# A change to a kernel

A Trainium2 kernel in raw Bass. Each change is traced through the code before it is run; then its result is given, and at the end why.

## The inputs

From the reference program:

~~~python
D_MODEL = 1024
BATCH = 1
SEQ = 512
DEPTH = 1
MIX_WIDTH = D_MODEL
A_HEADS = 4
A_DV = MIX_WIDTH // 2 // A_HEADS
A_DK = A_DV // 2
B_HEADS = 4
B_DV = MIX_WIDTH // 2 // B_HEADS
B_DK = B_DV // 2
A_QK = A_HEADS * A_DK
A_V = A_HEADS * A_DV
B_QK = B_HEADS * B_DK
B_V = B_HEADS * B_DV
GLA_RANK = 16
GLA_GATE_TEMP = 16.0
CONV_W = 3
D_FF = 2816
CHUNK = 64
EPS = 1e-6
IN_WIDTHS = (2 * A_QK, A_V, A_V, 4 * A_HEADS, B_QK, B_QK, B_V, B_V, 2 * GLA_RANK)
IN_COLS = 2 * A_QK + A_V + A_V + 4 * A_HEADS + B_QK + B_QK + B_V + B_V + 2 * GLA_RANK
DEPTH_2 = 2
N_EVEN = (DEPTH_2 + 1) // 2
N_ODD = DEPTH_2 // 2
MEM_LEN = 256
XA_HEADS = 4
XA_HEAD_DIM = D_MODEL // XA_HEADS
POOL_W = D_MODEL // 2
POOL_WINDOWS = (2, 4, 8, 16)
N_POOL_GROUPS = len(POOL_WINDOWS)
POOL_GROUP = POOL_W // N_POOL_GROUPS
CONV_W_2 = D_MODEL // 2
CONV_K = 31
MLA_HEADS = 16
QK_NOPE = 64
QK_ROPE = 32
V_HEAD = 64
Q_LORA = 384
KV_LORA = 256
ROPE_THETA = 10000.0
Q_BLOCK = 128
FFN_CONV_K = 3
NEG = -1e30
def setup_inputs(seed=0):
    out = dict(first_inputs(seed))
    for name, value in second_inputs(seed + 1).items():
        if name != "x":
            out[name + "_2"] = value
    return out
def setup_inputs(seed=0):
    import zlib
    import numpy as np
    out = dict(_drawn_inputs(seed))
    spreads = {}
    factors = {'mlstm_conv_b': 3.42,
     'gla_b': 8.0,
     'ffn_conv_b': 4.706,
     'norm_mix_g_2': 8.0,
     'norm_xa_g_2': 8.0,
     'norm_mem_g_2': 8.0,
     'norm_ffn_g_2': 8.0,
     'ffn_conv_b_2': 8.0,
     'pool_scale_2': 8.0,
     'conv_dw_b_2': 22.59,
     'conv_ln_g_2': 21.65,
     'conv_ln_b_2': 30.372,
     'mla_q_norm_g_2': 8.0,
     'mla_kv_norm_g_2': 8.0,
     'final_norm_g_2': 8.419}
    for name, (base, spread) in spreads.items():
        noise = np.random.default_rng([zlib.crc32(name.encode()), seed]).standard_normal(out[name].shape)
        drawn = base * np.exp(spread * noise) if base else spread * noise
        out[name] = __import__('jax').numpy.asarray(drawn.astype(out[name].dtype))
    for name, factor in factors.items():
        out[name] = (out[name] * factor).astype(out[name].dtype)
    return out
~~~

## The kernel

This version passes the check below. Parts that the changes do not touch are left out, as marked.

~~~python
import numpy as np
import concourse.bass as bass
from concourse import mybir
from contextlib import ExitStack
F32 = mybir.dt.float32
F32R = mybir.dt.float32r
I32 = mybir.dt.int32
ALU = mybir.AluOpType
ACT = mybir.ActivationFunctionType
AX = mybir.AxisListType
P = 128
S = 512
D = 1024
KD = D // P
NB = S // P
MEM = 256
# ... lines 17 to 22 stand in the diff
HALVES = (1, 2, 4, 8, 16, 32, 64)
POOL_WINDOWS = (2, 4, 8, 16)
CONV_K = 31
SUM_TAPS = {2: (1, 0), 3: (0, 0), 6: (1, 1), 9: (2, 0), 10: (3, 0), 12: (2, 1), 13: (3, 1), 15: (2, 2), 17: (3, 2),
            20: (3, 3)}
# ... lines 28 to 58 left out
for _i in range(3):
# ... lines 60 to 67 left out
    for _t, _c in enumerate(THIRDS):
# ... lines 69 to 74 left out
SEQ = []
# ... lines 76 to 95 left out
POS = {_key: _i for _i, _key in enumerate(SEQ)}
# ... lines 97 to 100 left out
TILES = [("lr_gates", 1), ("a_qk", (0,)), ("row_sum1", 1), ("col_sum1", 1), ("a_qk", (1,)), ("gate_cols", 1),
# ... lines 102 to 126 left out
for _i in range(3):
# ... lines 128 to 137 left out
    if _i == 2:
# ... lines 139 to 142 left out
        for _n in range(MLA_HEADS + 2):
            if _n < MLA_HEADS:
                TILES += [("score", range(3 * _n, 3 * _n + 3))]
            TILES += [("mla_v", {0: (4, 5), 1: (6,), 2: (7,)}.get(_n, ()))]
            if _n >= 3 and _n % 2:
                TILES += [("value", ((_n - 3) // 2,))]
            if 1 <= _n <= MLA_HEADS:
                TILES += [("turn", range(3 * _n - 3, 3 * _n))]
        TILES += [("mla_o", 8)]
# ... lines 152 to 155 left out
    if _i > 0:
        TILES += [(f"row_sum_x{_i - 1}", 1), (f"xq{_i - 1}", 8), (f"xatt{_i - 1}", 24), (f"xo{_i - 1}", 8)]
    TILES += [(f"row_sum_f{_i}", 1)]
    for _t, _c in enumerate(THIRDS):
        TILES += [(f"ff{_i}_gu{_t}", 2 * _c)]
        if (_i, _t) == (0, 0):
# ... lines 162 to 168 stand in the diff
    if _n not in TILE0:
        TILE0[_n] = _at
        _at += sum(len(_c) for _m, _c in TILES if _m == _n)
BANK, TURN, TILE_DONE = [0] * _at, [0] * _at, [None] * _at
_next, _uses, _others = 0, [0] * 8, 0
_count = {n: k for n, k, _ in UNITS}
for _n, _i in [(_n, _i) for _n, _c in TILES for _i in _c]:
    _t = TILE0[_n] + _i
    BANK[_t] = OWN_BANKS[_n][_i] if _n in OWN_BANKS else _next % 8
    _next = BANK[_t] + 1
    TURN[_t] = _uses[BANK[_t]]
    _uses[BANK[_t]] += 1
    if _n == "pc_out":
        TILE_DONE[_t] = ("unit", POS["pc_out", 3 + _i // 2 if _i < 6 else _i] + 1)
    elif _n in ("b_v", "q_pe") and _i < 3 or _n == "mla_v" and 4 <= _i < 7 or _n == "k_nope" and _i % 4 < 3 \
# ... lines 184 to 208 left out
POSTS = {"post0": ("w_out", (("norm_b", 2), ("w_out", 6))), "post1": ("ff0_d2", (("ff0_d2", 2), ("ff0_d2", 5)))}
# ... lines 210 to 212 left out
def program(nc, x_t, mem_t, positions, weights, pool_w, gla_w2, vecs, consts, masks, out):
    ctx = ExitStack()
    with ctx:
# ... lines 216 to 224 left out
        XT = at("XT", [P, KD, S])
# ... lines 226 to 229 left out
        actH = at("actH", [P, KD, S], F32R)
        actL = at("actL", [P, KD, S], F32R)
        mix_at = place[0]
        MIX = at("MIX", [P, KD, S])
        place[0] += 768
        raw = at("raw", [P, RING, UNIT])
        wH = at("wH", [P, RING, UNIT], F32R)
        wL = at("wL", [P, RING, UNIT], F32R)
# ... lines 238 to 243 left out
        rstd = at("rstd", [P, S])
        rcol = at("rcol", [P, NB])
        ssq = at("ssq", [P, S])
        sq = at("sq", [P, 2, S])
        lnb = at("lnb", [P, S])
# ... lines 249 to 358 left out
        def v(name, i=0):
            return VT[:, VEC[name] + i:VEC[name] + i + 1]
        def c(name, w=P):
            return CT[:, CONST[name]:CONST[name] + w]
        ident, ones, past, future = c("ident"), c("ones"), c("past"), c("future")
        upto, since, twice, neg_future = c("upto"), c("since"), c("twice"), c("neg_future")
        bank = [ctx.enter_context(nc.psum_tensor(f"bank{i}", [P, S], F32)) for i in range(8)]
        loaded = [sem(f"loaded{i}") for i in range(RING)]
        hi_split = sem("hi_split")
        split = sem("split")
        unit_done = sem("unit_done")
        tile_done = sem("tile_done")
# ... lines 371 to 377 left out
        rstd_ready = sem("rstd_ready")
        v_step, a_step = sem("v_step"), sem("a_step")
        out_done = sem("out_done")
        named = {}
        def sig(name):
            if name not in named:
                named[name] = sem(name)
            return named[name]
        def tile_wait(eng, n):
            kind, count = TILE_DONE[n]
            eng.wait_ge(unit_done if kind == "unit" else tile_done, count)
        def gone_wait(eng, n):
            eng.wait_ge(evacuated[BANK[n]], TURN[n] + 1)
        def free(ins, n):
            ins.then_inc(evacuated[BANK[n]], 1)
        def psum(n):
            return bank[BANK[n]]
        def walk(t, rows, first, dims):
            a = t[rows, 0, 0:1]
            return bass.AP(a.tensor, a.offset + first, [list(a.ap[0])] + [d for d in dims if d[1] > 1])
# ... lines 398 to 401 left out
        def seam_tile(norm, c_):
            return TILE0[SEAMS[norm]] + c_
        def seam_count(norm, c_):
            return KD * list(SEAMS).index(norm) + c_ + 1
# ... lines 406 to 432 left out
        def _(sp):
            def load(u, slot, w):
                sp.dma_start(raw[:, slot, 0:w], weights[u, :, 0:w]).then_inc(loaded[slot], 16)
            def exchange():
                for i in range(4):
                    gone_wait(sp, TILE0["a_qk"] + i)
# ... lines 439 to 442 left out
            def row_max(i):
                h, d = i // 2, i % 2
                if i == 1:
                    sp.wait_ge(sig("rows_ready"), 1)
                if i > 3:
                    sp.wait_ge(sig("max_used"), i - 3)
# ... lines 449 to 451 left out
            for u0, n, w, kind, ahead in runs:
# ... lines 453 to 455 left out
                while i0 < n and (u0 + i0 < RING or (n - i0) % RING or u0 + i0 <= POS["b_r", 0]):
                    for i in ahead_of.get(u0 + i0, ()):
                        row_max(i)
                    if u0 + i0 >= RING:
                        sp.wait_ge(split, u0 + i0 - RING + 1)
                    if u0 + i0 < 3:
                        for c_ in ((0,), (1,), range(2, KD))[u0 + i0]:
                            sp.dma_start(XT[:, c_, :], x_t[c_ * P:c_ * P + P, :]).then_inc(x_in[c_], 16)
                    load(u0 + i0 + ahead, (u0 + i0) % RING, w)
                    if u0 + i0 == 2:
                        sp.dma_start(CT[:, :], consts).then_inc(tables_in, 16)
                        sp.dma_start(W2[:, :, :], gla_w2).then_inc(tables_in, 16)
                    if u0 + i0 == RING - 1:
                        sp.dma_start(MASK[:, :, :], masks).then_inc(sig("level_masks"), 16)
                    i0 += 1
                if i0 < n:
                    with sp.Fori(0, (n - i0) // RING) as i:
                        for j in range(RING):
# ... lines 474 to 480 stand in the diff
            pool.wait_ge(sig("zero_set"), 1)
            nothing = zero[:, 0:1]
            skipped, taken = [0], [0]
            def split_lead():
                pool.wait_ge(loaded[0], 16)
                src = raw[:, 0, 0:8 * 48].rearrange("p (k c) -> p k c", k=KD)
                hi, lo = (t[:, 0, 0:8 * 48].rearrange("p (k c) -> p k c", k=KD) for t in (wH, wL))
                parts = ((slice(0, 32), slice(16, 48)), (slice(32, 48), slice(0, 16)))
                for to, at_ in parts:
                    ins = nc.gpsimd.tensor_tensor(hi[:, :, to], src[:, :, at_],
                                                  nothing.unsqueeze(1).broadcast_to([P, KD, at_.stop - at_.start]), ALU.add)
                ins.then_inc(hi_split, 1)
                pool.wait_ge(hi_split, 1)
                for to, at_ in parts:
                    ins = nc.gpsimd.tensor_tensor(lo[:, :, to], src[:, :, at_], hi[:, :, to].bitcast(F32), ALU.subtract)
                ins.then_inc(split, 1)
            def split_unit(u, slot, turn, w):
# ... lines 498 to 501 left out
                nc.gpsimd.tensor_tensor(wL[:, slot, 0:w], raw[:, slot, 0:w], wH[:, slot, 0:w].bitcast(F32),
                                        ALU.subtract).then_inc(split, 1)
# ... lines 504 to 526 left out
            for u0, n, w, kind, _ in runs:
# ... lines 528 to 534 left out
                if u0 == POS["a_o", 0]:
                    for j in range(n):
                        slot = (u0 + j) % RING
                        pool.wait_ge(sig("memory_hi"), j + 1)
                        nc.gpsimd.tensor_tensor(wL[:, slot, 0:w], raw[:, slot, 0:w], wH[:, slot, 0:w].bitcast(F32),
                                                ALU.subtract).then_inc(split, 1)
# ... lines 541 to 545 left out
                if kind == "memory":
                    with pool.Fori(0, n // RING) as i:
                        for j in range(RING):
                            slot = (u0 + j) % RING
                            pool.wait_ge(sig("memory_hi"), i * RING + (taken[0] + j + 1))
                            nc.gpsimd.tensor_tensor(wL[:, slot, 0:w], raw[:, slot, 0:w],
                                                    wH[:, slot, 0:w].bitcast(F32), ALU.subtract).then_inc(split, 1)
                    skipped[0] += n
                    taken[0] += n
                    continue
                while i0 < n and (u0 + i0 < RING or (n - i0) % RING):
                    u = u0 + i0
                    if u >= RING:
                        pool.wait_ge(unit_done, u - RING + 1)
# ... lines 560 to 562 left out
                        split_unit(u, u % RING, u // RING, w)
                    i0 += 1
                if i0 < n:
                    with pool.Fori(0, (n - i0) // RING) as i:
                        for j in range(RING):
# ... lines 568 to 573 stand in the diff
            def claim(n):
                if TURN[n] > 0:
                    pe.wait_ge(evacuated[BANK[n]], TURN[n])
            def three(out_, aH, aL, bH, bL, first, last):
                mm(out_, aH, bH, start=first, stop=False)
                mm(out_, aH, bL, start=False, stop=False)
                return mm(out_, aL, bH, start=False, stop=last)
            def wait_hn(norm, k):
                pe.wait_ge(hn_ready, KD * NORM[norm] + k + 1)
            def project(name, bH, bL, kd=KD, cols=S, ready=None, after={}, lead=0, order=None, late=0):
                order = range(COUNT[name]) if order is None else order
                def part(i, k):
                    u, n = POS[name, i], TILE0[name] + i
                    if k == 0:
                        pe.wait_ge(split, u + 1)
                        claim(n)
                    cut = slice(k * P, k * P + P)
                    last = three(psum(n)[:, 0:cols], wH[:, u % RING, cut], wL[:, u % RING, cut],
                                 bH[:, k, :], bL[:, k, :], k == 0, k == kd - 1)
                    if k == kd - 1:
                        last.then_inc(unit_done, 1)
# ... lines 595 to 607 left out
            def project_natural(name, aH, aL, kd, blocks, tile0, u0, units, after={}):
                for i in range(units):
                    u = u0 + i
                    pe.wait_ge(split, u + 1)
                    ks = [k for k in (2 * i, 2 * i + 1) if k < kd]
                    for b in range(blocks):
# ... lines 614 to 617 left out
                        for k in ks:
                            cut = slice((k - 2 * i) * S, (k - 2 * i) * S + S)
                            last = three(psum(n)[:, :], aH[:, k, tok], aL[:, k, tok], wH[:, u % RING, cut],
                                         wL[:, u % RING, cut], k == 0, k == kd - 1)
                    last.then_inc(unit_done, 1)
                    if i in after:
                        after[i]()
            def row_sums(n, norm, cols=S):
                if norm in SEAMS:
                    gone_wait(pe, seam_tile(norm, KD - 1))
                else:
                    pe.wait_ge(sq_used, SQ_END[norm])
                claim(n)
                mm(psum(n)[:, 0:cols], ones, ssq[:, 0:cols], start=True, stop=True).then_inc(tile_done, 1)
            def col_sums(n, norm, blocks=NB):
                pe.wait_ge(sq_used, SQ_END[norm])
                claim(n)
                for b in range(blocks):
                    last = mm(psum(n)[:, b:b + 1], ssq[:, b * P:b * P + P], ones[:, 0:1], start=True, stop=True)
                last.then_inc(tile_done, 1)
            def memory_key(i):
                u, n = POS["mem_k0", i], key_tile(i)
                if i == 0:
                    wait_hn("mem0", KD - 1)
                pe.wait_ge(split, u + 1)
                if i > 3 or i % 2 == 0:
                    claim(n)
                to = psum(n)[:, MEM:2 * MEM] if i in (1, 3) else psum(n)[:, 0:MEM]
                for k in range(KD):
                    cut = slice(k * P, k * P + P)
# ... lines 648 to 653 stand in the diff
                        project(f"ff{f}_gu0", hnH, hnL, ready=lambda k: wait_hn(norm, k), lead=3 if f == 0 else 2,
# ... lines 655 to 660 stand in the diff
            def lead_in(k):
                u, n = POS["lr_gates", 0], TILE0["lr_gates"]
                if k == 0:
                    pe.wait_ge(split, u + 1)
                    claim(n)
                cut = slice(k * 48, k * 48 + 48)
                last = three(psum(n)[0:48, :], wH[:, u % RING, cut], wL[:, u % RING, cut], hnH[:, k, :], hnL[:, k, :],
                             k == 0, k == KD - 1)
                if k == KD - 1:
                    last.then_inc(unit_done, 1)
            def key_query(i, k):
                u, n = POS["a_qk", i], TILE0["a_qk"] + i
                if k == 0:
                    pe.wait_ge(split, u + 1)
                    claim(n)
                cut = slice(k * P, k * P + P)
                last = three(psum(n)[:, :], wH[:, u % RING, cut], wL[:, u % RING, cut], hnH[:, k, :], hnL[:, k, :],
                             k == 0, k == KD - 1)
                if k == KD - 1:
                    last.then_inc(unit_done, 1)
# ... lines 681 to 684 left out
            def gate_columns():
# ... lines 686 to 691 left out
                last.then_inc(tile_done, 1)
            def cumulate():
# ... lines 694 to 703 left out
                last.then_inc(tile_done, 1)
            def gate_rows():
                gone_wait(pe, TILE0["cum"])
                for i, src in enumerate((aN, bN)):
# ... lines 708 to 711 left out
                    last.then_inc(tile_done, 1)
# ... lines 713 to 729 left out
            def score_tiles(h):
# ... lines 731 to 733 left out
                for j in range(0, NB, 2):
# ... lines 735 to 737 left out
                    mm(psum(n)[:, :], qkA[rows, 2 + h // 2, j * P:j * P + P], qkA[rows, h // 2, :], start=True,
                       stop=True).then_inc(tile_done, 1)
# ... lines 740 to 759 left out
            def value_block(b):
# ... lines 761 to 763 left out
                for k in range(KD):
                    u = POS["b_v", k // 2]
                    pe.wait_ge(split, u + 1)
                    cut = slice(k % 2 * S, k % 2 * S + S)
# ... lines 768 to 805 left out
            def gate_half(name, i, half):
# ... lines 807 to 810 left out
                for k in range(4 * half, 4 * half + 4):
                    cut = slice(k * P, k * P + P)
# ... lines 813 to 982 left out
            def out_pairs(pairs, half, ks):
                for k in ks:
# ... lines 985 to 988 left out
                    for i in pairs:
# ... lines 990 to 992 left out
                        for q in range(2):
# ... lines 994 to 996 left out
                            cut = slice((4 * q + k) * P, (4 * q + k) * P + P)
# ... lines 998 to 1009 left out
            for m in (6, 7):
# ... lines 1011 to 1013 left out
                for k in range(KD):
                    cut = slice(k * P, k * P + P)
# ... lines 1016 to 1020 left out
            def latent(i, ks):
                u, n = POS["w_dq", i], TILE0["w_dq"] + i
                for k in ks:
# ... lines 1024 to 1026 left out
                    cut = slice(k * P, k * P + P)
# ... lines 1028 to 1031 left out
            def key_position(k):
# ... lines 1033 to 1036 left out
                cut = slice(k * 32, k * 32 + 32)
# ... lines 1038 to 1076 left out
            def contents(name, i, per, kd, c0):
                u = POS[name, i]
                pe.wait_ge(split, u + 1)
                for q in range(per):
                    n = TILE0[name] + per * i + q
                    claim(n)
                    for k in range(kd):
                        cut = slice((q * kd + k) * P, (q * kd + k) * P + P)
# ... lines 1085 to 1093 left out
            for b in range(NB):
                n, tok = TILE0["q_pe"] + b, slice(b * P, b * P + P)
                claim(n)
                for k in range(3):
                    u = POS["q_pe", k // 2]
                    pe.wait_ge(split, u + 1)
                    cut = slice(k % 2 * S, k % 2 * S + S)
                    last = three(psum(n)[:, :], cH[:, k, tok], cL[:, k, tok], wH[:, u % RING, cut],
                                 wL[:, u % RING, cut], k == 0, k == 2)
                    if b == NB - 1 and k > 0:
                        last.then_inc(unit_done, 1)
                if b < NB - 1:
                    last.then_inc(tile_done, 1)
# ... lines 1107 to 1118 left out
            def later_value(b):
                u, n = POS["mla_v", 1], TILE0["mla_v"] + 4 + b
                pe.wait_ge(split, u + 1)
                claim(n)
                tok = slice(b * P, b * P + P)
                for k in range(2):
                    cut = slice(k * S, k * S + S)
                    last = three(psum(n)[:, :], cH[:, 3 + k, tok], cL[:, 3 + k, tok], wH[:, u % RING, cut],
                                 wL[:, u % RING, cut], k == 0, k == 1)
                last.then_inc(unit_done if b == NB - 1 else tile_done, 1)
            def att_scores(h):
# ... lines 1130 to 1132 left out
                for t, b, c0, o in SCORE_AT:
# ... lines 1134 to 1139 left out
                    if o != 1:
                        last.then_inc(tile_done, 1)
            def att_turn(h):
                for t in range(3):
                    claim(TILE0["turn"] + 3 * h + t)
                for _, b, _, o in SCORE_AT:
                    pe.wait_ge(sig("m_probs"), 4 * h + o + 1)
                    for j in range(b + 1):
# ... lines 1148 to 1151 left out
                        if (b, j) in ((2, 2), (1, 0), (1, 1)):
                            last.then_inc(tile_done, 1)
            def att_values(pair):
# ... lines 1155 to 1160 left out
                for j in range(NB):
                    for i in range(2):
                        h = 2 * pair + i
                        last = mm(psum(n)[64 * i:64 * i + 64, j * P:], VL[:, j, h * 64:h * 64 + 64],
                                  PX2[:, h % 4, ROWS_AT[j]:ROWS_AT[j] + S - j * P], start=(j == 0), stop=(j == NB - 1))
                last.then_inc(tile_done, 1)
# ... lines 1167 to 1172 left out
                    att_values((i - 3) // 2)
                if 1 <= i <= MLA_HEADS:
                    att_turn(i - 1)
            oH_, oL_ = (oHL[:, :, :].rearrange("p (a two) s -> p a two s", two=2)[:, :, i, :] for i in range(2))
# ... lines 1177 to 1183 stand in the diff
            run = nc.scalar.activation
            def link(ins):
                step[0] += 1
                ins.then_inc(a_step, 1)
                act.wait_ge(a_step, step[0])
            def square(src, cols=S, dst=None):
                if dst is None:
                    if nsq[0] >= 2:
                        act.wait_ge(sq_used, nsq[0] - 1)
                    dst = sq[:, nsq[0] % 2, 0:cols]
                run(dst, src, ACT.Square).then_inc(sq_ready, 1)
                nsq[0] += 1
            def high(dst, src, gain):
                run(dst, src, ACT.Copy, scale=gain).then_inc(hi_ready, 1)
            def head_square(h):
                gone_wait(act, TILE0[f"o{h // 2}"] + h % 2)
                run(sq[:, h % 2, :], YB[:, h, :], ACT.Square).then_inc(sig("head_sq"), 1)
            def norm_chunk(norm, c_):
                act.wait_ge(sig("x_added"), seam_count(norm, c_))
                if norm != "final":
                    high(hnH[:, c_, :], XT[:, c_, :], v(norm, c_))
                run(psum(seam_tile(norm, c_))[:, :], XT[:, c_, :], ACT.Square).then_inc(sig("seam_sq"), 1)
            def inverse_root(n, dst, tmp, width, cols=S, signal=None, rows=P):
# ... lines 1207 to 1210 left out
                run(dst, tmp, ACT.Exp, scale=-0.5).then_inc(signal, 1)
            def row_root(n, width=D):
                inverse_root(n, rstd[:, :], lnb[:, :], width, signal=rstd_ready)
            def memory_high(i):
                u = MEMORY[i]
                act.wait_ge(loaded[u % RING], 16 * (u // RING + 1))
                act.wait_ge(unit_done, u - RING + 1)
                run(wH[:, u % RING, :], raw[:, u % RING, :], ACT.Copy).then_inc(sig("memory_hi"), 1)
# ... lines 1219 to 1222 left out
            def feed_forward(f):
                base = TILE0[f"row_sum_f{f}"]
                row_root(base)
                for t, chunks in enumerate(THIRDS):
                    for j in range(chunks):
                        q = sum(THIRDS[:t]) + j
                        i, s_ = f * NF + q, q % 2
# ... lines 1230 to 1233 left out
                        run(psum(n)[:, :], gpad[:, s_, mid:mid + S], ACT.Identity, bias=v(f"fconv_b{f}", q),
                            scale=v(f"fconv_w{f}", 3 * q + 1)).then_inc(sig("conv_mid"), 1)
                        act.wait_ge(sig("conv_done"), g + 1)
                        free(run(cva[:, s_, :], psum(n)[:, :], ACT.Gelu_apprx_tanh if f == 0 else ACT.Silu), n)
                        if j == 0 and t > 0:
                            act.wait_ge(unit_done, LAST[f"ff{f}_d{t - 1}"])
                        act.wait_ge(sig("hval_ready"), i + 1)
                        run(actH[:, j, :], psum(n + 1)[:, :], ACT.Copy).then_inc(sig("hid_hi"), 1)
# ... lines 1242 to 1256 left out
            for c_ in range(KD):
# ... lines 1258 to 1261 left out
                run(bank[3 + c_ % 2][:, :], XT[:, c_, :], ACT.Copy).then_inc(sig("x_copied"), 1)
# ... lines 1263 to 1266 left out
            def conv_middle(i):
                act.wait_ge(sig("qk_in"), i + 1)
                run(psum(TILE0["a_qk"] + i)[:, :], cpad[:, i % 2, 2:2 + S], ACT.Identity, bias=v("mconv_b", i),
                    scale=v("mconv_w", 3 * i + 1)).then_inc(sig("conv_mid"), 1)
# ... lines 1271 to 1290 left out
            free(run(guardC[:, :, :, :], psum(n)[:, 0:64].rearrange("p (d b h) -> p d b h", d=2, b=NB), ACT.Exp,
                     scale=-1.0), n)
            def first_values():
                act.wait_ge(sig("rcol_ready"), 1)
                for b in range(NB):
                    n = TILE0["a_v"] + b
                    tile_wait(act, n)
                    free(run(VA[:, b, :, 0:P], psum(n)[:, :].rearrange("p (h e) -> p h e", h=4), ACT.Copy,
                             scale=rcol[:, b:b + 1]), n)
# ... lines 1300 to 1450 left out
            def post_norm(post, next_norm):
                n, first = TILE0[post], KD * list(POSTS).index(post)
# ... lines 1453 to 1579 left out
            def cross_attention(l, next_norm):
# ... lines 1581 to 1595 left out
                for h in range(4):
                    for pair in range(2):
# ... lines 1598 to 1601 left out
                        for q in range(2):
                            last = run(EX[:, pair, q, :], psum(n)[:, q * MEM:q * MEM + MEM], ACT.Exp,
                                       bias=xst[:, pair, 2 + q:3 + q], scale=1.0 / 16,
# ... lines 1605 to 1689 left out
            def att_probs(h):
                for t, b, c0, o in SCORE_AT:
# ... lines 1692 to 1695 left out
                    last = run(EM[:, h % 2, b, 0:w], psum(n)[:, c0 * P:c0 * P + w], ACT.Exp,
                               bias=mst[:, h % 2, o:o + 1], scale=-1.0, accum_out=mst[:, h % 2, 4 + o:5 + o])
# ... lines 1698 to 1721 left out
                    if i >= 5:
                        tile_wait(act, TILE0["value"] + (i - 5) // 2)
                    att_rows(i - 1)
            for c_ in range(KD):
# ... lines 1726 to 1737 stand in the diff
            tt, ts, stt = nc.vector.tensor_tensor, nc.vector.tensor_scalar, nc.vector.scalar_tensor_tensor
            def link(ins):
                step[0] += 1
                ins.then_inc(v_step, 1)
                dve.wait_ge(v_step, step[0])
            def add_squares(first, cols=S, src=None):
                dve.wait_ge(sq_ready, nsq[0] + 1)
                s_ = sq[:, nsq[0] % 2, 0:cols] if src is None else src
                if first:
                    ins = nc.vector.tensor_copy(ssq[:, 0:cols], s_)
                else:
                    ins = tt(ssq[:, 0:cols], ssq[:, 0:cols], s_, ALU.add)
# ... lines 1750 to 1752 left out
            def low(dst, src, gain, hi):
                dve.wait_ge(hi_ready, nhn[0] + 1)
                stt(dst, src, gain, hi.bitcast(F32), ALU.mult, ALU.subtract).then_inc(hn_ready, 1)
                nhn[0] += 1
            def norm_chunk(norm, c_):
                n = seam_tile(norm, c_)
                if norm != "final":
                    low(hnL[:, c_, :], XT[:, c_, :], v(norm, c_), hnH[:, c_, :])
                dve.wait_ge(sig("seam_sq"), seam_count(norm, c_))
                if c_ == 0:
                    free(nc.vector.tensor_copy(ssq[:, :], psum(n)[:, :]), n)
                else:
                    free(tt(ssq[:, :], psum(n)[:, :], ssq[:, :], ALU.add), n)
                gone_wait(dve, n)
            def root_wait():
                nroot[0] += 1
                dve.wait_ge(rstd_ready, nroot[0])
            def scaled(dst, n, rows=slice(0, P)):
                tile_wait(dve, n)
                free(tt(dst, psum(n)[rows, :], rstd[rows, :], ALU.mult), n)
            def convolve(pad, acc, left, right, w, q):
                nconv[0] += 1
                dve.wait_ge(sig("conv_mid"), nconv[0])
                link(stt(acc, pad[:, left:left + S], v(w, 3 * q), acc, ALU.mult, ALU.add))
                stt(acc, pad[:, right:right + S], v(w, 3 * q + 2), acc, ALU.mult, ALU.add).then_inc(sig("conv_done"), 1)
            def memory_norm():
                dve.wait_ge(mem_in, 48)
                for c_ in range(KD):
                    add_squares(c_ == 0, MEM)
                dve.wait_ge(sig("mem_root"), 1)
                for c_ in range(KD):
# ... lines 1784 to 1789 stand in the diff
                for s_ in range(2):
                    nc.vector.memset(gpad[:, s_, 0:2], 0.0)
                    link(nc.vector.memset(gpad[:, s_, 2 + S:4 + S], 0.0))
                for t, chunks in enumerate(THIRDS):
                    for j in range(chunks):
                        q = sum(THIRDS[:t]) + j
                        i, s_ = f * NF + q, q % 2
                        n = TILE0[f"ff{f}_gu{t}"] + 2 * j
                        tile_wait(dve, n)
                        tt(gpad[:, s_, 2:2 + S], psum(n)[:, :], rstd[:, :], ALU.mult).then_inc(sig("gate_in"), 1)
                        tile_wait(dve, n + 1)
                        tt(psum(n + 1)[:, :], psum(n + 1)[:, :], rstd[:, :], ALU.mult)
                        convolve(gpad[:, s_, :], psum(n)[:, :], left, right, f"fconv_w{f}", q)
                        gone_wait(dve, n)
                        tt(psum(n + 1)[:, :], psum(n + 1)[:, :], cva[:, s_, :], ALU.mult).then_inc(sig("hval_ready"), 1)
# ... lines 1805 to 1810 stand in the diff
                            if m == 0:
                                memory_norm()
                            continue
                        tile_wait(dve, n)
                        if f == 0 and t == 1:
                            gone_wait(dve, TILE0["ff0_d0"] + m)
                        if f == 0 and t == 2:
                            tt(psum(n)[:, :], psum(n)[:, :], acc[:, m, :], ALU.add).then_inc(sig("post_sum"), 1)
                            if m > 0:
                                post_squares("ff0_d2", m - 1)
                            continue
                        if t == 2:
                            tt(acc[:, m, :], psum(n)[:, :], acc[:, m, :], ALU.add).then_inc(sig("x_added"), 1)
                        else:
                            free(tt(acc[:, m, :], psum(n)[:, :], acc[:, m, :], ALU.add), n)
# ... lines 1826 to 1844 left out
            def post_norm(post, gain, next_norm):
                first = KD * list(POSTS).index(post)
                root = psum(TILE0[post])[:, :]
                root_wait()
                for name, m in POSTS[post][1]:
                    gone_wait(dve, TILE0[name] + m)
                def new_low(c_):
                    dve.wait_ge(sig("x_copied_back"), first + c_ + 1)
# ... lines 1853 to 1857 left out
                for c_ in range(KD):
                    fresh = fresh_bank(post, c_)
                    if c_ < KD - 1:
                        dve.wait_ge(sig("post_copied"), (KD - 1) * (first // KD) + c_ + 1)
# ... lines 1862 to 1865 left out
                    tt(fresh, MIX[:, c_, :], root, ALU.mult).then_inc(sig("post_scaled"), 1)
                    dve.wait_ge(sig("post_scaled"), first + c_ + 1)
                    stt(fresh, fresh, v(gain, c_), XT[:, c_, :], ALU.mult, ALU.add).then_inc(sig("x_new"), 1)
# ... lines 1869 to 1933 left out
            def weights(i):
# ... lines 1935 to 1939 left out
                for j in range(NB):
                    n = TILE0[f"s{h}"] + j
                    tile_wait(dve, n)
                    cols = slice(j * P, S) if d == 0 else slice(0, j * P + P)
# ... lines 1944 to 2281 left out
            def rotate(dst, n, temp, cos, sin, signal):
# ... lines 2283 to 2291 left out
                tt(dst, to, ssq[:, 0:heads * 32].rearrange("p (h c) -> p h c", c=32), ALU.add).then_inc(signal, 1)
# ... lines 2293 to 2325 left out
            scale = (64 + 32) ** -0.5
# ... lines 2327 to 2341 left out
            def att_inverse(h):
                for t, cols in enumerate((slice(0, 1), slice(1, 3), slice(3, 4))):
                    gone_wait(dve, TILE0["score"] + 3 * h + t)
                    nc.vector.reciprocal(mst[:, h % 2, 8 + cols.start:8 + cols.stop],
                                         mst[:, h % 2, 4 + cols.start:4 + cols.stop]).then_inc(sig("m_inverse"), 1)
# ... lines 2347 to 2355 left out
                    att_low((i - 3) // 2)
                if 1 <= i <= MLA_HEADS:
                    if i >= 5:
                        tile_wait(dve, TILE0["value"] + (i - 5) // 2)
                    att_rows(i - 1)
# ... lines 2361 to 2370 stand in the diff
    k, n = w.shape
    return w.reshape(k // P, P, n // P, P).transpose(2, 1, 0, 3).reshape(n // P, P, k)
def moving(w):
    k, n = w.shape
    units = []
    for g in range(n // S):
        chunks = [w[c * P:c * P + P, g * S:g * S + S] for c in range(k // P)]
        for i in range(0, len(chunks), 2):
            units.append(np.concatenate(chunks[i:i + 2], axis=1))
    return units
def lay_weights(a):
    w_in = a["w_in"][0]
    widths = (512, 512, 512, 16, 256, 256, 512, 512, 32)
    a_qk, a_v, a_o, gates, b_q, b_k, b_v, b_r, b_lr = np.split(w_in, np.cumsum(widths)[:-1], axis=1)
# ... lines 2385 to 2429 left out
def lay_vectors(a):
    cols = {
# ... lines 2432 to 2494 left out
~~~

## The check

Each version is built for the chip and then run in the instruction-level simulator with its race detector on. The run must end, and the outputs must be finite and agree with the reference within bounds. A version can fail by a data race, a semaphore race, a deadlock, NaN or inf, wrong values, a read of memory that it has not written, or a refusal by the build. The simulator fills memory that was never written with NaN and refuses most reads of bytes that still belong to an earlier tile.

## Change 1, to the kernel above

~~~diff
--- before.py
+++ after.py
@@ -17,6 +17,8 @@
 FF = 2816
 NF = FF // P
 THIRDS = (8, 8, 6)
+WHOLE = 5
+ENDS = (slice(0, 256), slice(256, 512))
 RING = 4
 UNIT = 1024
 BIG = 1e30
@@ -162,7 +164,7 @@
             TILES += [("ff0_d0", range(4)), ("mem_sums", 1), ("ff0_d0", range(4, 8))]
         else:
             TILES += [(f"ff{_i}_d{_t}", 8)]
-TILES += [("row_sum_end", 1)]
+TILES += [("row_sum_end", 2)]
 TILES = [(_n, range(_c) if isinstance(_c, int) else _c) for _n, _c in TILES]
 TILE0, _at = {}, 0
 for _n, _ in TILES:
@@ -474,7 +476,16 @@
                             u = u0 + i0 + j
                             sp.wait_ge(split, i * RING + (u - RING + 1))
                             load(i * RING + (u + ahead), u % RING, w)
-            sp.wait_ge(out_done, 16 * KD)
+            for c_ in range(KD):
+                sp.wait_ge(sig("end_early"), c_ + 1)
+                sp.dma_start(out[c_ * P:c_ * P + P, ENDS[0]], MIX[:, c_, ENDS[0]]).then_inc(out_done, 16)
+            for c_ in (0, 1):
+                sp.wait_ge(sig("end_shared"), c_ + 1)
+                sp.dma_start(out[c_ * P:c_ * P + P, ENDS[1]], MIX[:, c_, ENDS[1]]).then_inc(out_done, 16)
+            for c_ in (3, 5, 7):
+                sp.wait_ge(sig("end_late"), c_ - 1)
+                sp.dma_start(out[c_ * P:c_ * P + P, ENDS[1]], MIX[:, c_, ENDS[1]]).then_inc(out_done, 16)
+            sp.wait_ge(out_done, 16 * 2 * KD)
         @block.gpsimd
         def _(pool):
             nc.gpsimd.memset(zero[:, :], 0.0).then_inc(sig("zero_set"), 1)
@@ -568,6 +579,15 @@
                             u = u0 + i0 + j
                             pool.wait_ge(unit_done, i * RING + (u - RING + 1))
                             split_unit(i * RING + u, u % RING, i + u // RING, w)
+            for c_ in (0, 1):
+                pool.wait_ge(sig("x_added"), seam_count("final", c_))
+                nc.gpsimd.tensor_tensor(MIX[:, c_, ENDS[1]], XT[:, c_, ENDS[1]], v("final", c_).broadcast_to([P, 256]),
+                                        ALU.mult).then_inc(sig("end_gain"), 1)
+            pool.wait_ge(sig("end_root_copy"), 1)
+            for c_ in (0, 1):
+                pool.wait_ge(sig("end_gain"), c_ + 1)
+                nc.gpsimd.tensor_tensor(MIX[:, c_, ENDS[1]], MIX[:, c_, ENDS[1]], rstd[:, ENDS[1]], ALU.mult)\
+                    .then_inc(sig("end_shared"), 1)
         @block.tensor
         def _(pe):
             mm = nc.tensor.matmul
@@ -648,6 +668,44 @@
                     last = three(to, wH[:, u % RING, cut], wL[:, u % RING, cut], memH[0][:, k, :], memL[0][:, k, :],
                                  k == 0, k == KD - 1)
                 last.then_inc(unit_done, 1)
+            def last_down(chunks):
+                def part(i, k, cols):
+                    u, n = POS["ff2_d2", i], TILE0["ff2_d2"] + i
+                    if k == 0 and cols.start == 0:
+                        pe.wait_ge(split, u + 1)
+                        claim(n)
+                    cut = slice(k * P, k * P + P)
+                    last = three(psum(n)[:, cols], wH[:, u % RING, cut], wL[:, u % RING, cut],
+                                 actH[:, k, cols], actL[:, k, cols], k == 0, k == chunks - 1)
+                    if k == chunks - 1:
+                        if cols.stop == S:
+                            last.then_inc(unit_done, 1)
+                        else:
+                            last.then_inc(sig("end_half"), 1)
+                def half_sums(s_):
+                    n = TILE0["row_sum_end"] + s_
+                    pe.wait_ge(sig("end_sum"), s_ + 1)
+                    claim(n)
+                    first = mm(psum(n)[:, 0:256], ones, ssq[:, ENDS[s_]], start=True, stop=s_ == 0)
+                    if s_ == 0:
+                        first.then_inc(tile_done, 1)
+                    else:
+                        pe.wait_ge(sig("end_square"), 1)
+                        mm(psum(n)[:, 0:256], ones, sq[:, 0, 0:256], start=False, stop=True).then_inc(tile_done, 1)
+                for k in range(chunks):
+                    gone_wait(pe, TILE0["ff2_gu2"] + 2 * k + 1)
+                    for i in range(2):
+                        part(i, k, slice(0, S))
+                for i in range(2, WHOLE):
+                    for k in range(chunks):
+                        part(i, k, slice(0, S))
+                for s_ in range(2):
+                    for i in range(WHOLE, KD):
+                        for k in range(chunks):
+                            part(i, k, ENDS[s_])
+                        if (s_, i) == (1, WHOLE):
+                            half_sums(0)
+                half_sums(1)
             def feed_forward(f, norm):
                 for t, chunks in enumerate(THIRDS):
                     if t == 0:
@@ -655,6 +713,9 @@
                                 after={3 if f == 0 else 1: lambda: row_sums(TILE0[f"row_sum_f{f}"], norm)})
                     else:
                         project(f"ff{f}_gu{t}", hnH, hnL)
+                    if (f, t) == (2, 2):
+                        last_down(chunks)
+                        continue
                     project(f"ff{f}_d{t}", actH, actL, kd=chunks, lead=2,
                             after={3: lambda: row_sums(TILE0["mem_sums"], "mem", MEM)} if (f, t) == (0, 0) else {},
                             ready=lambda k: gone_wait(pe, TILE0[f"ff{f}_gu{t}"] + 2 * k + 1))
@@ -1177,7 +1238,6 @@
             project("mla_o", oH_, oL_, ready=lambda k: gone_wait(pe, TILE0["value"] + k), lead=2)
             cross_attention(1)
             feed_forward(2, "ffn2_1")
-            row_sums(TILE0["row_sum_end"], "final")
         @block.scalar
         def _(act):
             step, nsq = [0], [0]
@@ -1726,12 +1786,33 @@
                 norm_chunk("xa1", c_)
             cross_attention(1, "ffn2_1")
             feed_forward(2)
-            for c_ in range(KD):
+            for c_ in range(WHOLE):
                 norm_chunk("final", c_)
-            row_root(TILE0["row_sum_end"])
-            for c_ in range(KD):
-                act.wait_ge(sig("final"), c_ + 1)
-                act.dma_start(out[c_ * P:c_ * P + P, :], MIX[:, c_, :]).then_inc(out_done, 16)
+            ends = TILE0["row_sum_end"]
+            def end_square(s_, m):
+                act.wait_ge(sig("x_added"), seam_count("final", m) + (KD - WHOLE) * s_)
+                if (s_, m) == (1, KD - 1):
+                    run(sq[:, 0, 0:256], XT[:, m, ENDS[s_]], ACT.Square).then_inc(sig("end_square"), 1)
+                else:
+                    run(psum(seam_tile("final", m))[:, ENDS[s_]], XT[:, m, ENDS[s_]], ACT.Square)\
+                        .then_inc(sig("seam_sq"), 1)
+            def end_log(s_):
+                tile_wait(act, ends + s_)
+                link(run(lnb[:, ENDS[s_]], psum(ends + s_)[:, 0:256], ACT.Ln, bias=v("eps"), scale=1.0 / D))
+            for m in range(WHOLE, KD):
+                end_square(0, m)
+            nc.scalar.preload_act_table_set("natural_log_exp_and_others")
+            end_square(1, WHOLE)
+            end_log(0)
+            run(rstd[:, ENDS[0]], lnb[:, ENDS[0]], ACT.Exp, scale=-0.5).then_inc(sig("end_root"), 1)
+            for m in range(WHOLE + 1, KD):
+                end_square(1, m)
+            end_log(1)
+            run(psum(ends + 1)[:, ENDS[1]], lnb[:, ENDS[1]], ACT.Exp, scale=-0.5).then_inc(sig("end_root"), 1)
+            run(rstd[:, ENDS[1]], lnb[:, ENDS[1]], ACT.Exp, scale=-0.5).then_inc(sig("end_root_copy"), 1)
+            for c_ in (2, 4, 6):
+                act.wait_ge(sig("end_late"), c_ - 1)
+                act.dma_start(out[c_ * P:c_ * P + P, ENDS[1]], MIX[:, c_, ENDS[1]]).then_inc(out_done, 16)
         @block.vector
         def _(dve):
             step, nsq, nhn, nroot, nconv, posts = [0], [0], [0], [0], [0], [0]
@@ -1784,6 +1865,50 @@
                     tt(memT[:, c_, :], memT[:, c_, :], rmem[:, :], ALU.mult).then_inc(sig("mem_normed"), 1)
             def memory_low(l, c_):
                 low(memL[l][:, c_, :], memT[:, c_, :], v(f"mem{l}", c_), memH[l][:, c_, :])
+            def ending():
+                for m in range(WHOLE):
+                    n = TILE0["ff2_d2"] + m
+                    tile_wait(dve, n)
+                    tt(XT[:, m, :], psum(n)[:, :], XT[:, m, :], ALU.add).then_inc(sig("x_added"), 1)
+                    if m > 0:
+                        norm_chunk("final", m - 1)
+                norm_chunk("final", WHOLE - 1)
+                def add_half(s_, m):
+                    n = TILE0["ff2_d2"] + m
+                    if s_ == 0:
+                        dve.wait_ge(sig("end_half"), m - WHOLE + 1)
+                    else:
+                        tile_wait(dve, n)
+                    tt(XT[:, m, ENDS[s_]], psum(n)[:, ENDS[s_]], XT[:, m, ENDS[s_]], ALU.add).then_inc(sig("x_added"), 1)
+                def sum_half(s_, m):
+                    n = TILE0["ff2_d2"] + m
+                    dve.wait_ge(sig("seam_sq"), seam_count("final", m) + (KD - WHOLE) * s_)
+                    last = tt(ssq[:, ENDS[s_]], psum(n)[:, ENDS[s_]], ssq[:, ENDS[s_]], ALU.add)
+                    if m == KD - 1 - s_:
+                        last.then_inc(sig("end_sum"), 1)
+                    else:
+                        link(last)
+                def scale(c_):
+                    stt(MIX[:, c_, ENDS[0]], XT[:, c_, ENDS[0]], v("final", c_), rstd[:, ENDS[0]], ALU.mult, ALU.mult)\
+                        .then_inc(sig("end_early"), 1)
+                for m in range(WHOLE, KD):
+                    add_half(0, m)
+                    sum_half(0, m)
+                add_half(1, WHOLE)
+                sum_half(1, WHOLE)
+                dve.wait_ge(sig("end_root"), 1)
+                for c_ in range(5):
+                    scale(c_)
+                add_half(1, KD - 2)
+                sum_half(1, KD - 2)
+                scale(5)
+                add_half(1, KD - 1)
+                scale(6)
+                scale(7)
+                dve.wait_ge(sig("end_root"), 2)
+                for c_ in range(2, KD):
+                    stt(MIX[:, c_, ENDS[1]], XT[:, c_, ENDS[1]], v("final", c_), psum(TILE0["row_sum_end"] + 1)[:, ENDS[1]],
+                        ALU.mult, ALU.mult).then_inc(sig("end_late"), 1)
             def feed_forward(f, next_norm):
                 root_wait()
                 left, right = (1, 3) if f == 0 else (0, 2)
@@ -1805,6 +1930,9 @@
                         dve.wait_ge(sig("hid_hi"), i + 1)
                         free(tt(actL[:, j, :], psum(n + 1)[:, :], actH[:, j, :].bitcast(F32), ALU.subtract), n + 1)
                     acc = MIX if f == 0 else XT
+                    if (f, t) == (2, 2):
+                        ending()
+                        return
                     for m in range(KD):
                         n = TILE0[f"ff{f}_d{t}"] + m
                         if f == 0 and t == 0:
@@ -2361,10 +2489,6 @@
             add_to_x("mla_o", "xa1")
             cross_attention(1, "ffn2_1")
             feed_forward(2, "final")
-            root_wait()
-            for c_ in range(KD):
-                stt(MIX[:, c_, :], XT[:, c_, :], v("final", c_), rstd[:, :], ALU.mult, ALU.mult)\
-                    .then_inc(sig("final"), 1)
 def columns(a):
     return a.reshape(-1, P).T
 def stationary(w):
~~~

### Trace

1. The hunks in order.
 - Constants: WHOLE = 5, ENDS = columns 0:256 and 256:512.
 - TILES: `row_sum_end` goes from 1 tile to 2, the last in the list, so no earlier bank moves.
 - sync: output DMAs of MIX on `end_early`, `end_shared`, `end_late`; final wait 16*2*KD = 256.
 - gpsimd: gain for chunks 0,1 right half into MIX, then times rstd right half; `end_gain`, `end_shared`.
 - tensor: `last_down` replaces the project of ff2_d2 and the final row_sums; `end_half`, `unit_done`, `tile_done`.
 - scalar: norm_chunk for 0..4, half squares, two logs, roots, three DMAs.
 - vector: `ending()` replaces the last down loop and the final scale.

2. Tile counting. `TILE_DONE` for ff2_d2 is set in partly omitted code, presumably ("unit", POS+1). PE increments unit_done once per unit: for i < 5 with cols 0:512, `cols.stop == S` holds; for i >= 5 at ENDS[1], stop 512 also holds, at ENDS[0] `end_half`. Chunks 0 and 1 finish at k = 5 in order 0, 1; then 2,3,4; then right halves of 5,6,7. Eight increments in unit order. The row_sum_end tiles increment tile_done once each, in order. Does a unit-done wait for unit 5 hold past its left half? Yes, since it needs the right half's last matmul.

3. PSUM flags. Each half of chunk 5 starts at k == 0 with start=True in the same bank: the Trainium skill's PSUM page says first_mm clears bits of the whole 2 KiB bank, not data. The left half is finished (stop) before the right begins, so no partial sum is lost. For the left half, i=5, k=0..5 then i=6, and so on: different banks, since consecutive tiles take consecutive banks. Sound.

4. Bank conflict in chunks 5 to 7. PE writes columns 256:512 of bank(5) while VectorE reads columns 0:256 of it in `add_half(0, 5)`, ScalarE writes the square into `psum(seam_tile)[:, ENDS[0]]`, and VectorE reads that. PE order is left halves of 5, 6, 7, then right half of 5. `end_half` reaches 1 after left 5; VectorE then reads bank(5) while PE is on left 6 and left 7, but nothing makes PE hold right 5 until VectorE and ScalarE are done: `part(5, 0, ENDS[1])` has `cols.start == 256`, so neither the split wait nor claim runs. Is there any wait between? `half_sums(0)` comes after right 5. So PE's right 5 write can run while ScalarE writes bank(5) columns 0:256 or VectorE reads them.

5. Does something else order them? left 6 and left 7 have `pe.wait_ge(split...)` and `claim(n)`: claim waits `evacuated[BANK]` for earlier users of banks of tiles 6 and 7, which are ff2_gu2 tiles or earlier. ff2_gu2 has 12 tiles, then ff2_d2 8: tile 6 of ff2_d2 takes the bank of gu2 tile 10, i.e. 8 earlier, and tile 7 the bank of gu2 tile 11. Those were freed before k = 5 of the chunks 0 and 1 (`gone_wait` on 2k+1 = 11; the cva read of tile 10 by ScalarE comes earlier in the chain). These claims pass at once and do not involve chunk 5's readers.

6. How the times lie. Left 6 and left 7 are 2 x 18 matmuls of 256 columns each. VectorE's `add_half(0,5)` waits end_half 1, then reads bank(5), ScalarE squares into it on x_added, VectorE reads it again. Against this runs the same-bank rule: the skill's PSUM page says TensorE write with ScalarE or VectorE access of one bank and quadrant at once raises PSUM_COLLISION even at disjoint columns. No semaphore stops PE. In time: 36 float32r matmuls of 256 columns at, by the TensorE page's bf16 figure, roughly 0.11 us each make about 4 us, while the VectorE and ScalarE chain is about 0.4 + 0.5 + 0.4 us plus backlog for chunks 3 and 4. For chunk 5 the overlap may be avoided by luck. For chunk 6: end_half 2 arrives after left 6; PE's right 6 comes after left 7, right 5 and `half_sums(0)`, which waits `end_sum` 1.

7. That wait closes 6 and 7: `pe.wait_ge(sig("end_sum"), 1)` is met by sum_half(0, 7), the last of VectorE's left-half work (m == KD-1-0 = 7), after seam_sq for 7. So right 6 and right 7 follow all left accesses. Only right 5 stands before it. For left 7 against right 5: different banks, no matter.
 The question narrows to right 5 against add_half(0,5), the square of (0,5) and sum_half(0,5): no edge from either engine to PE. The only PE waits between left 5 and right 5 are those of step 5.

8. Does a race detector take bytes or banks as its unit? Bytes are disjoint: columns 0:256 against 256:512. Whether banks are compared by ordering or by actual overlap in time is not printed; the passing code does have concurrency in one bank? `memory_key` writes columns MEM:2*MEM in a bank whose other half the key before it used, claim skipped for i = 1 and 3; its readers' waits are omitted. So this stays open as a possible conflict.

9. Right half reads of the same bank: end_square(1,5) writes bank(5) right after x_added 6+3 count. Counts: seam_count("final",m) + 3*s_; x_added sequence: 0..4, then left 5,6,7 (counts base+6..8), right 5 (base+9), 6, 7. seam_count(5) = base+6, +3 = base+9. Agrees. seam_sq: 5 + left 3, right 5, right 6, and the last uses end_square: agrees; sum_half(1,6) has m == KD-2, the end_sum second. sq[:,0] old reader: earlier squares long done.

10. ScalarE's wait on tile ends+0 versus end_square(1,5): issued before end_log(0); PE half_sums(0) comes after right 5; VectorE add_half(1,5) precedes end_root wait. No cycle. Right 6 proceeds unconditionally. half_sums(1) claims bank of ends+1: ends takes the bank after ff2_d2 7, ie that of ff2_d2 0, and ends+1 that of ff2_d2 1, freed by norm_chunk's `free`. Fine.

11. `psum(ends+1)[:, ENDS[1]]` root: PE wrote 0:256 of that bank, ScalarE read it with link, then writes columns 256:512, VectorE reads after end_root 2. VectorE's ops before are elsewhere. rstd right half: gpsimd after end_root_copy. rstd left: earlier readers (VectorE gate mult) precede by hval chain. ScalarE's first exp carries the linked lnb. Sound.

12. MIX: last used in layer 0 (f=0) and post norms. GpSimd reads XT right 0,1 after x_added for base+1, 2: whole-chunk add. `v("final")` broadcast is legal SBUF. Its second op waits end_gain. DMA counts: 8 + 2 + 3 + 3 = 16, 256. end_late: chunks 2..7 count 1..6; 3→2, 5→4, 7→6; 2→1, 4→3, 6→5. Agree. VectorE stale reads: XT right 7 written at add_half(1,7), then two scales and an end_root wait before reading; scale(5) reads left 5, linked via seam_sq. ssq written without link at sum_half(0,7): next touches the right columns only.

13. The weighing: the counters, wraps and tables agree; the riskiest access is PE's right half of chunk 5 in a bank whose left half VectorE and ScalarE are still using. Its bytes are disjoint, and about 4 us of PE work lies between, but no wait orders it. The skill calls same-bank access at once an error, so a conflict is forecast if anything fails, with the time gap making a clean run nearly as likely.

Verdict before the run: it passes the check (chance of passing: 57 in 100).

### Result

The version failed with a data race.

~~~text
PsumBankConflict: PSUM bank conflict (core 0): PE WRITE(bank3) and the earlier Activation WRITE(bank3) both use PSUM bank 3, partitions 0-31, and nothing orders them: the earlier instruction is Activation instruction #978 and engine PE is only synchronized with Activation instructions through #972.
Prior Instruction I-13938 : ACT Activation wait:S[x_added]>=46 out=[dt.float32@bank3_set:[[512, 128], [1, 256]]] in=[dt.float32@XT_49_set+2560:[[4096, 128], [1, 256]], 0, 1, 0] func=ActivationFunctionType.Square  update:S[seam_sq]++1
Current Instruction I-11987 :  PE Matmult out=[dt.float32@bank3_set+256:[[512, 128], [1, 256]]] in=[dt.float32r@actH_52_set+256:[[4096, 128], [1, 256]], dt.float32r@wH_56_set+2048:[[4096, 128], [1, 128]]] start_tensor_calc=True stop_tensor_calc=False tile_size=(128, 128) tile_position=(0, 0) 
~~~

## Trying a fix

Steps 4 and 7 found it: bank3 is chunk 5's bank; Activation #978, waiting x_added 46, squares its left half, while PE, synchronized only through #972, starts the right half. PE needs a wait covering VectorE's reads too; x_added 47 follows them and still lets left 7 overlap.

~~~diff
--- before.py
+++ after.py
@@ -701,4 +701,6 @@
                         part(i, k, slice(0, S))
                 for s_ in range(2):
+                    if s_ == 1:
+                        pe.wait_ge(sig("x_added"), seam_count("final", WHOLE + 1))
                     for i in range(WHOLE, KD):
                         for k in range(chunks):
~~~

Count 47 comes from `add_half(0, 6)`, issued after `sum_half(0, 5)` has waited for the square and linked its own read, so all left accesses of bank3 precede PE's right half. Its `end_half` count of 2 is raised before the new wait, so no cycle arises. Chunks 6 and 7 stay behind `end_sum`. The remaining risk is a fault later in the ending that the first stop hid. Chance of passing: 86 in 100.

The patched version passed the check.

The pass confirms that PE can hold the right half of chunk 5 for `x_added` 47 without deadlock and that no other fault in the ending stops the check; the patched version was not run on a chip. The patch cures the fault. It asks slightly more than needed: `sum_half(0, 5)` would suffice, but PE also waits for `add_half(0, 6)`. It gives up PE's freedom to start right 5 directly after left 7. The printed code shows no second place to mend.

## Why change 1 failed

The message's rule decides: two engines' accesses to one PSUM bank in the same 32 partitions must be ordered, even at different columns. Before the change, the matmuls of each `ff2_d2` tile all ended before its reader's `tile_wait` passed, and PE came to the tile's bank once, through `claim(n)`. The split gives one bank a second PE visit and keeps `claim(n)` for the first.

A run on a chip can go wrong too: the Trainium skill's PSUM page gives `PSUM_COLLISION` for a TensorE write beside a ScalarE write in one bank and quadrant, disjoint columns included (one host). It needs overlap in time.

The trace in hindsight. Steps 4 to 7 reached the exact pair. Step 8 then left it open, asking whether banks are compared "by ordering or by actual overlap in time". The message answers that: it reports the conflict because "nothing orders them". No overlap is required.

Step 6 weighed about 4 us of PE work against a shorter VectorE and ScalarE chain, using a bf16 rate for float32r. Elapsed time is no order, so that comparison could not close anything. Step 8 also leaned on `memory_key` as a precedent for sharing a bank, although the waits of its readers stand in left-out lines and could not be examined.

Step 13 therefore called a clean run "nearly as likely" and forecast a pass at 57, against the finding in step 7. The counts in steps 5, 7 and 9 recount correctly: the 8-tile bank distance, `end_sum` from chunk 7, and the `x_added` offset 9. Step 10's "Right 6 proceeds unconditionally" is wrong: `half_sums(0)` holds PE on `end_sum` before right 6, though this makes no cycle. The patched version keeps that wait for right 6 and right 7 and adds one for right 5.

To carry over. When a change makes PE return to a PSUM bank that ScalarE or VectorE has been using, as with column halves drained separately, check that the return is ordered after every earlier access of theirs to that bank in the same 32 partitions. Disjoint columns and an estimated time gap do not supply that order.
